# A change to a kernel

A Trainium2 kernel in raw Bass. Each change is traced through the code before it is run; then its result is given, and at the end why.

## The inputs

From the reference program:

~~~python
D_MODEL = 1024
BATCH = 1
SEQ = 512
DEPTH = 2
DEC_BATCH = 8
DEC_SEQ = 16
PAST_LEN = 256
CHUNK = 64
HEAD_DIM = 64
N_MLSTM_HEADS = 4
N_ATT_HEADS = 8
N_POOL_GROUPS = 4
POOL_GROUP_DIM = 64
POOL_WINDOWS = (2, 4, 8, 16)
POOL_HIST = 15
D_MLSTM = N_MLSTM_HEADS * HEAD_DIM
D_ATT = N_ATT_HEADS * HEAD_DIM
D_POOL = N_POOL_GROUPS * POOL_GROUP_DIM
D_MIX = D_MLSTM + D_ATT + D_POOL
N_IDX_HEADS = 4
D_IDX = 64
TOPK_MAX = 256
IDX_QBLK = 32
N_BUCKETS = 32
MAX_DISTANCE = 128
D_FF = 2816
N_EXPERTS = 8
TOP_K = 2
D_FF_EXPERT = 1408
N_DENSE = (DEPTH + 1) // 2
N_MOE = DEPTH // 2
D_IN = 4 * D_MLSTM + 2 * N_MLSTM_HEADS + 3 * D_ATT + N_IDX_HEADS * D_IDX + D_IDX + N_IDX_HEADS + D_POOL
FORGET_BIAS = 3.0
EPS = 1e-6
kernel_name = 'hybrid_streaming_mlstm_dsa_pool_step'
_drawn_inputs = setup_inputs
def setup_inputs(seed: int = 0) -> dict:
    key = jax.random.key(seed)
    keys = list(jax.random.split(key, 40))
    counter = [0]
    def nrm(shape, scale=1.0):
        k = keys[counter[0]]
        counter[0] += 1
        return jax.random.normal(k, shape, jnp.float32) * scale
    D = D_MODEL
    inputs = {
        'x_prompt': nrm((BATCH, SEQ, D)),
        'x_sample': nrm((DEC_BATCH, DEC_SEQ, D)),
        'c_prompt': nrm((BATCH, D)),
        'c_sample': nrm((DEC_BATCH, D)),
        'cache_k': nrm((DEPTH, DEC_BATCH, PAST_LEN, N_ATT_HEADS, HEAD_DIM)),
        'cache_v': nrm((DEPTH, DEC_BATCH, PAST_LEN, N_ATT_HEADS, HEAD_DIM)),
        'cache_kidx': nrm((DEPTH, DEC_BATCH, PAST_LEN, D_IDX)),
        'state_C': nrm((DEPTH, DEC_BATCH, N_MLSTM_HEADS, HEAD_DIM, HEAD_DIM), 0.5),
        'state_n': nrm((DEPTH, DEC_BATCH, N_MLSTM_HEADS, HEAD_DIM)),
        'state_m': nrm((DEPTH, DEC_BATCH, N_MLSTM_HEADS)),
        'state_pool': nrm((DEPTH, DEC_BATCH, POOL_HIST, D_POOL)),
        'rel_bias': nrm((N_BUCKETS, N_ATT_HEADS), 0.5),
        'norm_g': 1.0 + nrm((DEPTH, 2, D), 0.02),
        'w_ada': nrm((DEPTH, D, 6 * D), 0.5 * D ** -0.5),
        'b_ada': nrm((DEPTH, 6 * D), 0.02),
        'w_in': nrm((DEPTH, D, D_IN), D ** -0.5),
        'b_gates': jnp.concatenate([nrm((DEPTH, N_MLSTM_HEADS), 0.1),
                                    FORGET_BIAS + nrm((DEPTH, N_MLSTM_HEADS), 0.1)], axis=-1),
        'w_pool': nrm((DEPTH, N_POOL_GROUPS, POOL_GROUP_DIM, POOL_GROUP_DIM), POOL_GROUP_DIM ** -0.5),
        'pool_scale': 1.0 + nrm((DEPTH, D_POOL), 0.02),
        'w_out': nrm((DEPTH, D_MIX, D), D_MIX ** -0.5),
        'w1': nrm((N_DENSE, D, D_FF), D ** -0.5),
        'w3': nrm((N_DENSE, D, D_FF), D ** -0.5),
        'w2': nrm((N_DENSE, D_FF, D), D_FF ** -0.5),
        'w_router': nrm((N_MOE, D, N_EXPERTS), D ** -0.5),
        'b_router': nrm((N_MOE, N_EXPERTS), 0.01),
        'we1': nrm((N_MOE, N_EXPERTS, D, D_FF_EXPERT), D ** -0.5),
        'we3': nrm((N_MOE, N_EXPERTS, D, D_FF_EXPERT), D ** -0.5),
        'we2': nrm((N_MOE, N_EXPERTS, D_FF_EXPERT, D), D_FF_EXPERT ** -0.5),
        'final_g': 1.0 + nrm((D,), 0.02),
    }
    return inputs
def setup_inputs(seed=0):
    import zlib
    import numpy as np
    out = dict(_drawn_inputs(seed))
    spreads = {}
    factors = {'pool_scale': 4.941, 'b_router': 5.067, 'final_g': 2.933}
    for name, (base, spread) in spreads.items():
        noise = np.random.default_rng([zlib.crc32(name.encode()), seed]).standard_normal(out[name].shape)
        drawn = base * np.exp(spread * noise) if base else spread * noise
        out[name] = __import__('jax').numpy.asarray(drawn.astype(out[name].dtype))
    for name, factor in factors.items():
        out[name] = (out[name] * factor).astype(out[name].dtype)
    return out
~~~

## The kernel

This version passes the check below. Parts that the changes do not touch are left out, as marked.

~~~python
import math
from contextlib import ExitStack
import numpy as np
import concourse.bass as bass
from concourse import mybir
P = 128
D = 1024
KD = D // P
TP = 512
NB, TS = 8, 16
T = TP + NB * TS
NT = T // P
NTP = TP // P
DEPTH = 2
PAST = 256
NH, HD = 8, 64
# ... lines 17 to 20 left out
KEYS_S = PAST + TS
SEL_P = min(256, TP // 4)
SEL_S = min(256, KEYS_S // 4)
# ... lines 24 to 29 stand in the diff
MARK = -3e38
SCALE = HD ** -0.5
NBUK = 32
NREL = 640
# ... lines 34 to 36 left out
NSLOT = 4
SLOT = 2816
Z_CHUNKS = ["mq", "mk", "mo", "mv", "iq", "ik", "aq0", "aq1", "ak0", "ak1", "av0", "av1", "pu"]
OUT_CHUNKS = 4
W2_CHUNKS = [2, 2, 2, 1, 1]
EXPERT_CHUNKS = NF + len(W2_CHUNKS)
# ... lines 43 to 50 left out
def shape_constants():
# ... lines 52 to 56 left out
    c["causal"] = np.stack([caus, np.where(own, caus, NEG)], 1).astype(np.float32)
    c["batch_of"] = (p[:, None] // TS == np.arange(NB)).astype(np.float32)
    c["batch_row"] = np.broadcast_to((p[None, :] // TS == np.arange(NB)[:, None]).reshape(1, -1),
# ... lines 60 to 66 stand in the diff
    c["restart"] = np.broadcast_to(rst, (MH, PADS)).copy()
    rel = np.arange(NREL) - (TP - 1)
    half, exact = NBUK // 2, NBUK // 4
    n = np.abs(rel)
# ... lines 71 to 85 left out
class Tally:
    def __init__(self):
        self.count, self.step, self.i, self.start = {}, {}, None, {}
    def add(self, name, n=1):
        self.count[name] = self.count.get(name, 0) + n
# ... lines 91 to 93 left out
        if self.i is None or name not in self.step:
            return c
        return self.i * self.step[name] + (c - self.first * self.step[name])
    def enter(self, i, steps, first=0):
        self.i, self.step, self.first = i, steps, first
        self.start = dict(self.count)
    def leave(self, trips):
        for name, c in self.count.items():
            used = c - self.start.get(name, 0)
            assert used == self.step.get(name, 0), (name, used, self.step.get(name))
            self.count[name] = c + used * (trips - 1)
        self.i = None
def z_units():
    out, b = [], 0
    for q, chunk in enumerate(Z_CHUNKS):
# ... lines 109 to 116 left out
            b += 2
        if chunk == "ik":
            for t in range(NT):
# ... lines 120 to 126 stand in the diff
    AX = mybir.AxisListType.X
    ctx = ExitStack()
    with ctx:
        def sb(name, shape):
            return ctx.enter_context(nc.sbuf_tensor(name, shape, F32))
        def sem(name):
            return ctx.enter_context(nc.semaphore(name))
        def along(ap, axis, n):
            u = ap.unsqueeze(axis)
            s = list(u.shape)
            s[axis] = n
            return u.broadcast_to(s)
        XT = sb("residual_t", [P, KD, T])
        HT = sb("hidden_t", [P, KD, T])
        MIX = sb("mix_t", [P, KD, T])
        WR = sb("weight_ring", [P, NSLOT, SLOT])
        MOD = sb("modulation_t", [P, DEPTH, 6 * KD, 1 + NB])
        VEC = sb("vectors_t", [P, 2 * P])
        ident = sb("ident", [P, P])
        ones = sb("ones", [P, P])
# ... lines 147 to 157 left out
        REG = sb("region", [P, 16400])
        TMP = sb("scratch", [P, 4750])
        V_ADA, V_NORM, V_FIN, V_POOL = 0, DEPTH * 6 * KD, P, P + KD
        def carver(t):
            at = [0]
            def carve(*shape, parts=P):
                n = int(np.prod(shape))
                v = t[0:parts, at[0]:at[0] + n]
                at[0] += n
                assert at[0] <= t.shape[1], at[0]
                names = "abcd"[:len(shape)]
                if len(shape) > 1:
                    v = v.rearrange(f"p ({' '.join(names)}) -> p {' '.join(names)}",
                                    **{k: s for k, s in zip(names[1:], shape[1:])})
                return v
            return carve
# ... lines 174 to 178 left out
        MQ, MK = r(2, T), r(2, T)
        IQ, IK = r(2, T), r(T)
        AV = r(NT, NH * HD)
        MVA = r(NT, MH, HD + 1)
        MO = r(NT, MH * HD)
# ... lines 184 to 190 stand in the diff
        CT9 = r(KD, 1 + NB)
        restart = carver(MIX[:, 0:2, :].rearrange("p k t -> p (k t)"))(PADS, parts=MH)
        batch_row = carver(SEL[:, :])(NB, P)
        h = carver(HTf)
# ... lines 195 to 227 left out
        KOUT, KIO, PUO = h(2, NH * HD), h(NT, HD), h(2, 2 * P)
        g = carver(TMP)
        RS, NT2, NTS = g(T), g(2, T), g(P)
# ... lines 231 to 239 stand in the diff
        stage_done = sem("stage_done")
        act_link, dve_link = sem("act_link"), sem("dve_link")
        weights_in = [sem(f"weights_in{s}") for s in range(NSLOT)]
        weights_used = sem("weights_used")
        x_in, consts_in, bias_out, bias_in = sem("x_in"), sem("consts_in"), sem("bias_out"), sem("bias_in")
        silu_c_ready, bias_row_ready = sem("silu_c_ready"), sem("bias_row_ready")
        squares_ready, root_ready = sem("squares_ready"), sem("root_ready")
        scaled_ready, modulated = sem("scaled_ready"), sem("modulated")
        state_in, state_out = sem("state_in"), sem("state_out")
        forget_abs_ready, softplus_ready = sem("forget_abs_ready"), sem("softplus_ready")
        exponents_ready, gates_ready, decay_rows_ready = sem("exponents_ready"), sem("gates_ready"), sem("decay_rows_ready")
        tokens_ready = sem("tokens_ready")
        masked_q_ready = sem("masked_q_ready")
        intra_logs_ready = sem("intra_logs_ready")
        max_rows_ready, decays_log_ready, decays_ready = sem("max_rows_ready"), sem("decays_log_ready"), sem("decays_ready")
        pool_rows_ready = sem("pool_rows_ready")
        intra_ready, key_weights_ready, h_ready, state_ready = sem("intra_ready"), sem("key_weights_ready"), sem("h_ready"), sem("state_ready")
        kidx_in, kidx_t_ready = sem("kidx_in"), sem("kidx_t_ready")
        relu_ready, relu_used = sem("relu_ready"), sem("relu_used")
        bias_head_in = [sem("bias_head_in0"), sem("bias_head_in1")]
        bias_head_used = sem("bias_head_used")
        logits_ready, exp_ready, probs_ready, pv_done = sem("logits_ready"), sem("exp_ready"), sem("probs_ready"), sem("pv_done")
        q_blocks_ready = sem("q_blocks_ready")
        kv_in = [sem("kv_in0"), sem("kv_in1")]
        kv_t_done, k_t_ready = sem("kv_t_done"), sem("k_t_ready")
# ... lines 265 to 272 stand in the diff
        UNITS = z_units()
        STATE_INS = 16 * 6
        STATE_OUTS = 2 * 16 * 3
        tiles = lambda t: slice(t * P, (t + 1) * P)
        SAMPLE = slice(TP, T)
# ... lines 278 to 282 left out
        ctx.enter_context(nc.allow_non_contiguous_dma(reason="a few rows of gate biases and states"))
        block = ctx.enter_context(nc.Block())
        @block.sync
        def _(sp):
            n = Tally()
            slots = Tally()
            def chunk(parts):
                q = slots.count.get("q", 0)
                slots.count["q"] = q + 1
                before = n.add("weights_used") - NSLOT
                if q >= NSLOT:
                    sp.wait_ge(weights_used, before)
                for dst, src in parts(WR[:, q % NSLOT, :]):
                    sp.dma_start(dst, src).then_inc(weights_in[q % NSLOT], 16)
            def rows(w):
                return w.rearrange("(k p) n -> p k n", p=P)
            def cols(w, spans):
                total = sum(s[1] for s in spans)
                def parts(slot):
# ... lines 302 to 308 left out
            sp.dma_start(XIN[:, 0:NTP, :], a["x_prompt"].rearrange("a (t p) d -> p (a t) d", p=P)).then_inc(x_in, 16)
            sp.dma_start(XIN[:, NTP, :], a["x_sample"].rearrange("b t d -> (b t) d")).then_inc(x_in, 16)
            for l in range(DEPTH):
                w = a["w_ada"][l, :, :].rearrange("(k p) (m n) -> m p k n", p=P, n=D)
                first = 0
                if l == 0:
                    first = 1
                    for part in range(4):
                        chunk(cols(w[0, :, :, :], [(256 * part, 256)]))
                with sp.Fori(first, 6) as i:
                    n.enter(i, {"weights_used": 4}, first)
                    q0 = slots.count.get("q", 0)
# ... lines 321 to 325 left out
            for l in range(DEPTH):
# ... lines 327 to 332 left out
                             "ik": [(C_IK, HD), (C_IK, HD), (C_MI, 8), (C_IW, 4)]}[name]
                    chunk(cols(w, spans))
# ... lines 335 to 341 stand in the diff
                    if l % 2 == 0:
                        w1, w3 = (a[x][l // 2, :, :].rearrange("(k p) (e n) -> e p k n", p=P, e=2) for x in ("w1", "w3"))
                        w2 = a["w2"][l // 2, :, :].rearrange("(e k p) n -> e p k n", p=P, e=2)
# ... lines 345 to 351 stand in the diff
                            return [(view[:, :, 0, :], w1[:, :, tiles(f)]), (view[:, :, 1, :], w3[:, :, tiles(f)])]
                        chunk(up)
                    at = 0
# ... lines 355 to 362 stand in the diff
                for dst, src in pairs:
                    pool.dma_start(dst, src).then_inc(s, 16)
            def after(stage):
                pool.wait_ge(stage_done, 3 * (STAGES.index(stage) + 1))
            load(consts_in,
# ... lines 368 to 371 left out
                 (ROWS[0:V_NORM, 0, :], a["b_ada"].rearrange("l (k p) -> (l k) p", p=P)),
                 (ROWS[V_NORM:P, 0, :], a["norm_g"].rearrange("l i (k p) -> (l i k) p", p=P)),
# ... lines 374 to 379 stand in the diff
            for hd in range(NH):
                load(bias_in, (BS[hd * TS:(hd + 1) * TS, :],
                               bass.AP(bias_rows.tensor, hd * P * NREL + TP - 1 - PAST, [[NREL - 1, TS], [1, KEYS_S]])))
            for l in range(DEPTH):
# ... lines 384 to 427 left out
                for t in range(NT):
                    pool.wait_ge(k_rows_ready, l * NT + t + 1)
                    dst = (o["new_k_prompt"][l, 0, tiles(t), :, :].rearrange("t h d -> t (h d)") if t < NTP
# ... lines 431 to 437 left out
                for b in range(NB):
                    load(tok_out, (o["new_pool_sample"][l, b, :, :], PUO[(b + 1) * TS - HIST:(b + 1) * TS, 1, :]))
                if l % 2:
                    after(f"norm2_{l}")
# ... lines 442 to 448 stand in the diff
                    dst = (o["y_prompt"][0, tiles(t), half * TP:(half + 1) * TP] if t < NTP
                           else o["y_sample"].rearrange("b t d -> (b t) d")[:, half * TP:(half + 1) * TP])
                    load(y_out[(2 * t + half) % 4], (dst, YO[:, (2 * t + half) % 4, :]))
# ... lines 452 to 456 left out
                pool.wait_ge(k_rows_out[s], 16 * K_ROWS[s] * DEPTH)
        @block.tensor
# ... lines 459 to 464 stand in the diff
            def take(s, inc=1):
                wait(s, n.add(s.name, inc))
            def claim(*banks):
                for b in banks:
                    if holder[b]:
# ... lines 470 to 476 stand in the diff
                    holder[b] = done
                return done
            def mm(out, lhsT, rhs, first, last):
                return nc.tensor.matmul(out, lhsT, rhs, start=first, stop=last)
            def tr(out, in_):
                k = in_.shape[0]
                return nc.tensor.transpose(out, in_, ident[0:k, 0:k])
            def free_weights(ins):
                if release[0]:
                    ins.then_inc(weights_used, 1)
                    release[0] = False
            def arrived(q, dmas=1):
                take(weights_in[q % NSLOT], 16 * dmas)
            def stage(name):
                pe.drain().then_inc(stage_done, 1)
# ... lines 492 to 498 stand in the diff
            for k in range(KD):
                b = 2 * (k % 4)
# ... lines 501 to 511 left out
            wait(silu_c_ready, 1)
# ... lines 513 to 563 left out
            for l in range(DEPTH):
# ... lines 565 to 684 left out
                unit = 0
# ... lines 686 to 818 left out
                q += OUT_CHUNKS
                pe.drain().then_inc(weights_used, 1)
                release[0] = False
# ... lines 822 to 845 stand in the diff
                        arrivals[weights_in[(q + j) % NSLOT].name] += 32 if j < NF else 16
                    n.enter(i, {"act_drained": NF, "dve_drained": NF + KD, "ffn_act_ready": NF, **arrivals})
                    loop_starts()
# ... lines 849 to 899 left out
        def _(act):
            n = Tally()
            def take(s, inc=1):
                act.wait_ge(s, n.add(s.name, inc))
            def func(out, in_, f, **kw):
                return nc.scalar.activation(out, in_, f, **kw)
            def copy(out, in_):
                return func(out, in_, ACT.Copy)
            def drained(ins):
                ins.then_inc(act_drained, 1)
            def link(ins):
                ins.then_inc(act_link, 1)
                take(act_link)
            def also(s):
                act.drain().then_inc(s, 1)
            def stage(name):
                act.drain().then_inc(stage_done, 1)
                act.wait_ge(stage_done, 3 * (STAGES.index(name) + 1))
# ... lines 918 to 947 left out
            for l in range(DEPTH):
# ... lines 949 to 951 left out
                for kind, chunk, name, part, banks, who in UNITS:
# ... lines 953 to 956 left out
                    if kind == "f":
                        dst = {"mq": MQ[:, part, 0:TP], "mk": MK[:, part, 0:TP], "iq": IQ[:, part, 0:TP], "ik": IK[:, 0:TP],
# ... lines 959 to 1001 left out
                unit = 0
# ... lines 1003 to 1056 left out
                for half in range(2):
                    at = slice(half * HD, (half + 1) * HD)
                    scale = lambda k: VEC[at, V_POOL + 2 * l + k:V_POOL + 2 * l + k + 1]
                    for k in range(2):
                        take(for_act)
                        drained(func(MIX[at, 6 + k, 0:TP], PS[at, 1 + 2 * half + k, :], ACT.Identity, scale=scale(k)))
                    take(for_act)
                    func(MIX[at, 6, SAMPLE], PS[at, 5 + half, 0:P], ACT.Identity, scale=scale(0))
                    drained(func(MIX[at, 7, SAMPLE], PS[at, 5 + half, P:2 * P], ACT.Identity, scale=scale(1)))
# ... lines 1066 to 1073 left out
                stage(f"out{l}")
                for s in range(2):
                    act.wait_ge(k_rows_out[s], 16 * K_ROWS[s] * (l + 1))
# ... lines 1077 to 1094 stand in the diff
                        take(for_act)
                        take(silu_used)
                        func(SG[:, f % 2, 0:TP], PS[:, 4 * (f % 2), :], ACT.Silu)
                        drained(func(SG[:, f % 2, SAMPLE], PS[:, 4 * (f % 2) + 1, 0:P], ACT.Silu))
# ... lines 1099 to 1111 left out
        def _(dve):
            n = Tally()
            v = nc.vector
            def take(s, inc=1):
                dve.wait_ge(s, n.add(s.name, inc))
            def link(ins):
                ins.then_inc(dve_link, 1)
                take(dve_link)
            def drained(ins, then_read=False):
                ins.then_inc(dve_drained, 1)
                k = n.add("dve_drained")
                if then_read:
                    dve.wait_ge(dve_drained, k)
            def also(s):
                dve.drain().then_inc(s, 1)
            def stage(name):
                dve.drain().then_inc(stage_done, 1)
                dve.wait_ge(stage_done, 3 * (STAGES.index(name) + 1))
            def copy(out, in_):
                return v.tensor_copy(out, in_)
            def tt(out, x, y, op):
                return v.tensor_tensor(out, x, y, op)
            def stt(out, x, s, y, op0, op1):
                return v.scalar_tensor_tensor(out=out, in0=x, scalar=s, in1=y, op0=op0, op1=op1)
# ... lines 1136 to 1175 left out
            for l in range(DEPTH):
# ... lines 1177 to 1181 left out
                for kind, chunk, name, part, banks, who in UNITS:
# ... lines 1183 to 1186 left out
                    if kind == "f":
# ... lines 1188 to 1190 left out
                        dst = {"mq": MQ[:, part, SAMPLE], "mk": MK[:, part, SAMPLE], "iq": IQ[:, part, SAMPLE], "ik": IK[:, SAMPLE],
# ... lines 1192 to 1306 left out
                unit = 0
                for t in (1, 2, 3, NTP):
# ... lines 1309 to 1321 left out
                    count = SEL_P if t < NTP else SEL_S
# ... lines 1323 to 1413 left out
                drained(copy(KIO[:, :, :], PS[:, 2, 0:NT * HD].rearrange("p (t d) -> p t d", t=NT)))
# ... lines 1415 to 1430 left out
                for s in range(2):
                    dve.wait_ge(k_rows_out[s], 16 * K_ROWS[s] * (l + 1))
# ... lines 1433 to 1439 stand in the diff
                    drained(tt(RLG[:, :, 0:NE], PS[:, 0, 0:NT * NE].rearrange("p (t e) -> p t e", t=NT),
                               along(BRB[:, :], 1, NT), ALU.add), True)
                    for t in range(NT):
                        ins = v.max(TT8[:, t, :], RLG[:, t, 0:NE])
                    link(ins)
                    tt(E2[:, :], TT8[:, :, 1], TT8[:, :, 0], ALU.subtract).then_inc(pair_diff_ready, 1)
# ... lines 1446 to 1450 left out
                    for t in range(NT):
                        ins = v.match_replace(RM2[:, t, :], RU8[:, t, :], RM1[:, t, :], MARK)
                    link(ins)
# ... lines 1454 to 1469 stand in the diff
                with dve.Fori(0, trips) as i:
                    n.enter(i, {"banks_for_dve": NF + KD, "dve_drained": NF + KD, "silu_ready": NF, "ffn_act_ready": NF})
                    for f in range(NF):
                        b = 4 * (f % 2) + 2
# ... lines 1474 to 1482 stand in the diff
                    for m in range(KD):
                        b = 2 * (m % 4)
                        take(for_dve)
                        tt(MIX[:, m, 0:TP], MIX[:, m, 0:TP], PS[:, b, :], ALU.add)
                        drained(tt(MIX[:, m, SAMPLE], MIX[:, m, SAMPLE], PS[:, b + 1, 0:P], ALU.add))
# ... lines 1488 to 1502 left out
def kernel(**inputs):
# ... lines 1504 to 1509 left out
    for name in _INS:
        x = _np.ascontiguousarray(inputs[name])
        arrays[f"in_{name}"] = x
# ... lines 1513 to 1522 stand in the diff
~~~

## The check

Each version is built for the chip and then run in the instruction-level simulator with its race detector on. The run must end, and the outputs must be finite and agree with the reference within bounds. A version can fail by a data race, a semaphore race, a deadlock, NaN or inf, wrong values, a read of memory that it has not written, or a refusal by the build. The simulator fills memory that was never written with NaN and refuses most reads of bytes that still belong to an earlier tile.

## Change 1, to the kernel above

~~~diff
--- before.py
+++ after.py
@@ -24,6 +24,9 @@
 FE = 1408
 NF = FE // P
 NE = 8
+PASS = 256
+MAX_PASSES = NE + 2 * T // PASS
+NW = PASS // P
 EPS = 1e-6
 NEG = -1e30
 INADM = -2e38
@@ -60,7 +63,10 @@
                                      (P, NB * P)).astype(np.float32).reshape(P, NB, P).copy()
     c["spread"] = (own_spread()).astype(np.float32)
     c["delta4"] = np.broadcast_to(np.eye(MH)[:, :, None], (MH, MH, P)).astype(np.float32).copy()
-    c["sel8"] = np.broadcast_to(np.eye(NE)[:, :, None], (NE, NE, P)).astype(np.float32).copy()
+    c["before"] = (p[:, None] < p[None, :]).astype(np.float32)
+    c["pass_numbers"] = np.arange(16, dtype=np.float32)[None, :]
+    c["token_ids"] = (p[:, None] + P * np.arange(NT)[None, :]).astype(np.float32)
+    c["no_tokens"] = np.zeros((MAX_PASSES * PASS, 1), np.int32)
     rst = np.ones(PADS, np.float32)
     rst[0:TP:P] = 0
     rst[TP::TS + 1] = 0
@@ -120,7 +126,8 @@
                 out.append(("t", q, "small", t, (b % 8,), "dve"))
                 b += 1
     return out
-def build(nc, a, c, o, bias_rows):
+def build(nc, a, c, o, d):
+    bias_rows = d["bias_rows"]
     F32 = mybir.dt.float32
     ACT = mybir.ActivationFunctionType
     ALU = mybir.AluOpType
@@ -184,7 +191,11 @@
         PUP, PUS = r(2, HIST + TP), r(2, NB, HIST + TS)
         SM = r(NT, 12)
         r = carver(REG)
-        ACTT, CB, SG = r(NF, T), r(NE, T), r(2, T)
+        ACTT, SG = r(NF, T), r(2, T)
+        r = carver(REG)
+        GR, XG, ACTM, YB, SGM, HRB = r(NW, D), r(KD, PASS), r(NF, PASS), r(NW, D), r(2, PASS), r(NT, D)
+        r = carver(REG)
+        YA, YC = r(2, D), r(2, D)
         r = carver(REG)
         XIN, CIN, ROWS = r(NT, D), r(D, parts=1 + NB), r(2, P)
         BROW, BUK, RBT = r(NH, NREL), r(NREL, parts=NBUK), r(NH, parts=NBUK)
@@ -231,9 +242,17 @@
         g = carver(TMP)
         RLG, RM1, RM2, RMK = g(NT, 16), g(NT, 16), g(NT, 16), g(NT, 8)
         TT8, RT8, RU8, E2, GA, GB = g(NT, 8), g(NT, 8), g(NT, 8), g(NT), g(NT), g(NT)
-        COMB, BRB, WRT, COMBT, SEL8 = g(NT, NE), g(NE), g(KD, NE), g(T, parts=NE), g(NE, P, parts=NE)
+        BRB, WRT, BEFORE, PNUM, TOKF = g(NE), g(KD, NE), g(P), g(16, parts=1), g(NT)
+        MS, SLOT_OF, S1F, S2F = g(NT, NE), g(NT, NE), g(NT), g(NT)
+        CNT, NPASS, CUM, OFF, ETAB = g(NE), g(NE), g(NE), g(NE), g(16, NE, parts=1)
+        ETABF, CMB = g(16, parts=1), g(4, P)
         g = carver(TMP)
         YO = g(4, TP)
+        I32 = mybir.dt.int32
+        SLOT1, SLOT2, TOKI = (ctx.enter_context(nc.sbuf_tensor(x, [P, NT], I32)) for x in ("slot1", "slot2", "token_ids"))
+        PASSES = ctx.enter_context(nc.sbuf_tensor("passes", [1, 32], I32))
+        IDX = ctx.enter_context(nc.sbuf_tensor("pass_tokens", [P, NW], I32))
+        NOTE = ctx.enter_context(nc.sbuf_tensor("wait_carriers", [P, 2], F32))
         PS = ctx.enter_context(nc.psum_tensor("banks", [P, 8, 512], F32))
         for_act, for_dve = sem("banks_for_act"), sem("banks_for_dve")
         act_drained, dve_drained = sem("act_drained"), sem("dve_drained")
@@ -265,8 +284,16 @@
         pool_in, pooled_ready = sem("pool_in"), sem("pooled_ready")
         k_rows_ready, tok_out = sem("k_rows_ready"), sem("tok_out")
         k_rows_out = [sem("k_rows_out0"), sem("k_rows_out1")]
-        router_in, pair_diff_ready, pair_exp_ready, comb_ready = sem("router_in"), sem("pair_diff_ready"), sem("pair_exp_ready"), sem("comb_ready")
+        router_in, pair_diff_ready, pair_exp_ready = sem("router_in"), sem("pair_diff_ready"), sem("pair_exp_ready")
         silu_ready, silu_used, ffn_act_ready = sem("silu_ready"), sem("silu_used"), sem("ffn_act_ready")
+        slots_clear, slots_out, h_rows_ready, h_rows_out = sem("slots_clear"), sem("slots_out"), sem("h_rows_ready"), sem("h_rows_out")
+        masks_ready, slots_ready = sem("masks_ready"), sem("slots_ready")
+        moe_for_act, moe_for_dve = sem("moe_banks_for_act"), sem("moe_banks_for_dve")
+        moe_act_drained, moe_dve_drained = sem("moe_act_drained"), sem("moe_dve_drained")
+        pass_tokens_in, gathered_in, gathered_used = sem("pass_tokens_in"), sem("gathered_in"), sem("gathered_used")
+        moe_y_ready, moe_y_out, spare_filled = sem("moe_y_ready"), sem("moe_y_out"), sem("spare_filled")
+        pair_in = [sem("pair_in0"), sem("pair_in1")]
+        first_scaled, pair_summed, pair_used = sem("first_scaled"), sem("pair_summed"), sem("pair_used")
         y_rows_ready = sem("y_rows_ready")
         y_out = [sem(f"y_out{s}") for s in range(4)]
         K_ROWS = (3, 2)
@@ -335,7 +362,11 @@
                 w = rows(a["w_out"][l, :, :])
                 for part in range(OUT_CHUNKS):
                     chunk(cols(w, [(256 * part, 256)]))
-                trips = 2 if l % 2 == 0 else NE
+                if l % 2:
+                    sp.wait_ge(slots_ready, l // 2 + 1)
+                    trips = sp.value_load(PASSES[0:1, 0:1], min_val=NE, max_val=MAX_PASSES)
+                else:
+                    trips = 2
                 with sp.Fori(0, trips) as i:
                     n.enter(i, {"weights_used": EXPERT_CHUNKS})
                     q0 = slots.count["q"]
@@ -345,7 +376,8 @@
                     else:
                         w1, w3, w2 = (a[x][l // 2, :, :, :].rearrange("e (k p) n -> e p k n", p=P)
                                       for x in ("we1", "we3", "we2"))
-                    w1, w3, w2 = (x[bass.ds(i, 1), :, :, :].rearrange("e p k n -> p (e k) n") for x in (w1, w3, w2))
+                    e = sp.value_load(PASSES[0:1, bass.ds(i + 1, 1)], min_val=0, max_val=NE - 1) if l % 2 else i
+                    w1, w3, w2 = (x[bass.ds(e, 1), :, :, :].rearrange("e p k n -> p (e k) n") for x in (w1, w3, w2))
                     for f in range(NF):
                         def up(slot, f=f):
                             view = slot[:, 0:KD * 2 * P].rearrange("p (k w n) -> p k w n", w=2, n=P)
@@ -355,8 +387,8 @@
                     for blocks in W2_CHUNKS:
                         chunk(cols(w2, [(at, blocks * P)]))
                         at += blocks * P
-                    slots.count["q"] = q0 + EXPERT_CHUNKS * trips
-                    n.leave(trips)
+                    slots.count["q"] = q0 + EXPERT_CHUNKS * 2
+                    n.leave(2)
         @block.gpsimd
         def _(pool):
             def load(s, *pairs):
@@ -374,6 +406,7 @@
                  (ROWS[0:KD, 1, :], a["final_g"].rearrange("(k p) -> k p", p=P)),
                  (ROWS[KD:KD + 2 * DEPTH, 1, :], a["pool_scale"].rearrange("l (k p) -> (l k) p", p=P)),
                  (BUK[:, :], c["bucket"]), (RBT[:, :], a["rel_bias"]))
+            load(slots_clear, (d["token_of_slot"], c["no_tokens"]))
             pool.wait_ge(bias_row_ready, 1)
             load(bias_out, (bias_rows.rearrange("h p i -> p h i"), BROW[:, :, :]))
             pool.wait_ge(bias_out, 16)
@@ -442,7 +475,43 @@
                     load(router_in,
                          (WRT[:, :, :], a["w_router"][l // 2, :, :].rearrange("(k p) e -> p k e", p=P)),
                          (BRB[:, :], a["b_router"][l // 2:l // 2 + 1, :].broadcast_to([P, NE])),
-                         (SEL8[:, :, :], c["sel8"]))
+                         (BEFORE[:, :], c["before"]), (PNUM[:, :], c["pass_numbers"]), (TOKF[:, :], c["token_ids"]))
+                    for t in range(NT):
+                        pool.wait_ge(h_rows_ready, t + 1)
+                        load(h_rows_out, (d["h_rows"][tiles(t), :], HRB[:, t, :]))
+                    extra = d["y_rows"][NE * PASS:MAX_PASSES * PASS, :].rearrange("(r t p) n -> r p t n", t=NT, p=P)
+                    load(spare_filled, *((extra[r, :, :, :], HRB[:, :, :]) for r in range((MAX_PASSES - NE) * NW // NT)))
+                    pool.wait_ge(slots_clear, 16)
+                    pool.wait_ge(slots_ready, 1)
+                    for t in range(NT):
+                        for slot in (SLOT1, SLOT2):
+                            pool.indirect_dma_start(
+                                d["token_of_slot"], bass.IndirectOffsetOnAxis(ap=slot[:, t:t + 1], axis=0),
+                                TOKI[:, t:t + 1], None, bounds_check=MAX_PASSES * PASS - 1).then_inc(slots_out, 16)
+                    pool.wait_ge(slots_out, 16 * 2 * NT)
+                    pool.wait_ge(h_rows_out, 16 * NT)
+                    passes = pool.value_load(PASSES[0:1, 0:1], min_val=NE, max_val=MAX_PASSES)
+                    by_slot = d["token_of_slot"].rearrange("(i s p) o -> i p (s o)", s=NW, p=P)
+                    with pool.Fori(0, passes) as i:
+                        pool.wait_ge(gathered_used, i * 2 + 1)
+                        pool.dma_start(IDX[:, :], by_slot[bass.ds(i, 1), :, :].rearrange("i p s -> p (i s)"))\
+                            .then_inc(pass_tokens_in, 16)
+                        pool.wait_ge(pass_tokens_in, i * 16 + 16)
+                        nc.gpsimd.tensor_tensor(NOTE[:, 0:1], TOKF[:, 0:1], TOKF[:, 0:1], ALU.add).then_inc(gathered_used, 1)
+                        for part in range(NW):
+                            pool.indirect_dma_start(
+                                GR[:, part, :], None, d["h_rows"],
+                                bass.IndirectOffsetOnAxis(ap=IDX[:, part:part + 1], axis=0),
+                                bounds_check=T - 1).then_inc(gathered_in, 16)
+                    after(f"ffn{l}")
+                    for t in range(NT):
+                        if t >= 2:
+                            pool.wait_ge(pair_used, t - 1)
+                        for dst, slot in ((YA, SLOT1), (YC, SLOT2)):
+                            pool.indirect_dma_start(
+                                dst[:, t % 2, :], None, d["y_rows"],
+                                bass.IndirectOffsetOnAxis(ap=slot[:, t:t + 1], axis=0),
+                                bounds_check=MAX_PASSES * PASS - 1).then_inc(pair_in[t % 2], 16)
             for t in range(NT):
                 for half in range(2):
                     pool.wait_ge(y_rows_ready, 2 * t + half + 1)
@@ -459,6 +528,7 @@
         def _(pe):
             n = Tally()
             holder = [None] * 8
+            signals = {"act": (for_act, act_drained), "dve": (for_dve, dve_drained)}
             release = [False]
             def wait(s, value):
                 pe.wait_ge(s, value)
@@ -470,7 +540,7 @@
                         wait(*holder[b])
                         holder[b] = None
             def hand(ins, who, *banks):
-                ready, drained = (for_act, act_drained) if who == "act" else (for_dve, dve_drained)
+                ready, drained = signals[who]
                 ins.then_inc(ready, 1)
                 done = (drained, n.add(drained.name))
                 for b in banks:
@@ -492,7 +562,7 @@
                 wait(stage_done, 3 * (STAGES.index(name) + 1))
             def loop_starts():
                 holder[:] = [None] * 8
-                for s in (act_drained, dve_drained):
+                for _, s in signals.values():
                     wait(s, n.value(s.name))
             wait(consts_in, 16 * CONST_LOADS)
             wait(x_in, 32)
@@ -822,24 +892,100 @@
                 stage(f"out{l}")
                 norm(f"norm2_{l}")
                 if l % 2:
-                    take(router_in, 48)
-                    claim(0)
                     for t in range(NT):
+                        for half in range(2):
+                            b = 4 + (2 * t + half) % 4
+                            claim(b)
+                            for k in range(4):
+                                ins = tr(PS[:, b, tiles(k)], HT[:, 4 * half + k, tiles(t)])
+                            hand(ins, "act", b)
+                        if t == 0:
+                            take(router_in, 80)
+                            claim(0)
+                            for u in range(NT):
+                                for k in range(KD):
+                                    ins = mm(PS[:, 0, u * NE:(u + 1) * NE], HT[:, k, tiles(u)], WRT[:, k, :],
+                                             k == 0, k == KD - 1)
+                            hand(ins, "dve", 0)
+                    take(masks_ready)
+                    claim(1)
+                    for t in range(NT):
+                        out = PS[:, 1, t * NE:(t + 1) * NE]
+                        for u in range(t):
+                            mm(out, ones[:, :], MS[:, u, :], u == 0, False)
+                        mm(out, BEFORE[:, :], MS[:, t, :], t == 0, True)
+                    for u in range(NT):
+                        ins = mm(PS[:, 1, 64:64 + NE], ones[:, :], MS[:, u, :], u == 0, u == NT - 1)
+                    hand(ins, "dve", 1)
+                stage(f"route{l}")
+                if l % 2:
+                    signals.update(act=(moe_for_act, moe_act_drained), dve=(moe_for_dve, moe_dve_drained))
+                    holder[:] = [None] * 8
+                    passes = pe.value_load(PASSES[0:1, 0:1], min_val=NE, max_val=MAX_PASSES)
+                    with pe.Fori(0, passes) as i:
+                        arrivals = {w.name: 0 for w in weights_in}
+                        for j in range(EXPERT_CHUNKS):
+                            arrivals[weights_in[(q + j) % NSLOT].name] += 32 if j < NF else 16
+                        n.enter(i, {"moe_act_drained": 1 + NF + 2 * len(W2_CHUNKS), "moe_dve_drained": 1 + NF,
+                                    "ffn_act_ready": NF, "gathered_in": 16 * NW, **arrivals})
+                        take(gathered_in, 16 * NW)
                         for k in range(KD):
-                            ins = mm(PS[:, 0, t * NE:(t + 1) * NE], HT[:, k, tiles(t)], WRT[:, k, :], k == 0, k == KD - 1)
-                    hand(ins, "dve", 0)
-                    take(comb_ready)
-                    claim(1, 2)
+                            for part in range(NW):
+                                ins = tr(PS[:, k // 2, (k % 2) * PASS + part * P:(k % 2) * PASS + (part + 1) * P],
+                                         GR[:, part, tiles(k)])
+                            if k == 3:
+                                first = hand(ins, "act", 0, 1)
+                        second = hand(ins, "dve", 2, 3)
+                        pe.drain().then_inc(gathered_used, 1)
+                        wait(*first)
+                        wait(*second)
+                        for f in range(NF):
+                            arrived(q + f, 2)
+                            Wf = WR[:, (q + f) % NSLOT, 0:KD * 2 * P].rearrange("p (k w n) -> p k w n", w=2, n=P)
+                            for which, who in ((0, "act"), (1, "dve")):
+                                b = (2 * f + which) % 8
+                                claim(b)
+                                for k in range(KD):
+                                    ins = mm(PS[:, b, 0:PASS], Wf[:, k, which, :], XG[:, k, :], k == 0, k == KD - 1)
+                                    if k == 0 and which == 0:
+                                        free_weights(ins)
+                                hand(ins, who, b)
+                            release[0] = True
+                        unit = 2 * NF
+                        for j, blocks in enumerate(W2_CHUNKS):
+                            arrived(q + NF + j)
+                            Wf = WR[:, (q + NF + j) % NSLOT, 0:NF * blocks * P].rearrange("p (f n) -> p f n", n=blocks * P)
+                            for part in range(NW):
+                                b = unit % 8
+                                unit += 1
+                                claim(b)
+                                for f in range(NF):
+                                    if j == 0 and part == 0:
+                                        take(ffn_act_ready)
+                                    ins = mm(PS[:, b, 0:blocks * P], ACTM[:, f, tiles(part)], Wf[:, f, :],
+                                             f == 0, f == NF - 1)
+                                    if f == 0 and part == 0:
+                                        free_weights(ins)
+                                hand(ins, "act", b)
+                            release[0] = True
+                        pe.drain().then_inc(weights_used, 1)
+                        release[0] = False
+                        loop_starts()
+                        n.leave(2)
+                    signals.update(act=(for_act, act_drained), dve=(for_dve, dve_drained))
+                    stage(f"ffn{l}")
                     for t in range(NT):
-                        ins = tr(PS[0:NE, 1 + t // NTP, (t % NTP) * P:(t % NTP + 1) * P], COMB[:, t, :])
-                    wait(*hand(ins, "act", 1, 2))
-                    for e in range(NE):
-                        b = 2 * (e % 4)
-                        claim(b, b + 1)
-                        mm(PS[:, b, :], SEL8[:, e, :], COMBT[:, 0:TP], True, True)
-                        hand(mm(PS[:, b + 1, 0:P], SEL8[:, e, :], COMBT[:, SAMPLE], True, True), "act", b, b + 1)
-                stage(f"route{l}")
-                trips = NE if l % 2 else 2
+                        take(pair_summed)
+                        for half in range(2):
+                            b = 2 * (t % 2) + half
+                            claim(b)
+                            for k in range(4):
+                                ins = tr(PS[:, b, tiles(k)], YA[:, t % 2, tiles(4 * half + k)])
+                            hand(ins, "dve", b)
+                        pe.drain().then_inc(pair_used, 1)
+                    stage(f"resid{l}")
+                    continue
+                trips = 2
                 with pe.Fori(0, trips) as i:
                     arrivals = {w.name: 0 for w in weights_in}
                     for j in range(EXPERT_CHUNKS):
@@ -1077,18 +1223,51 @@
                 act.wait_ge(tok_out, 16 * TOK_OUTS * (l + 1))
                 norm(f"norm2_{l}", lambda k: mod(l, 4, k)[:, 0:1], lambda k: mod(l, 3, k)[:, 0:1])
                 if l % 2:
+                    for t in range(NT):
+                        for half in range(2):
+                            take(for_act)
+                            drained(copy(HRB[:, t, half * TP:(half + 1) * TP], PS[:, 4 + (2 * t + half) % 4, :]))
+                        also(h_rows_ready)
                     take(pair_diff_ready)
                     func(E2[:, :], E2[:, :], ACT.Exp).then_inc(pair_exp_ready, 1)
-                    take(for_act)
-                    copy(COMBT[:, 0:TP], PS[0:NE, 1, :])
-                    drained(copy(COMBT[:, SAMPLE], PS[0:NE, 2, 0:P]))
-                    for e in range(NE):
-                        b = 2 * (e % 4)
-                        take(for_act)
-                        copy(CB[:, e, 0:TP], PS[:, b, :])
-                        drained(copy(CB[:, e, SAMPLE], PS[:, b + 1, 0:P]))
+                    act.drain().then_inc(moe_y_out, 16)
                 stage(f"route{l}")
-                trips = NE if l % 2 else 2
+                if l % 2:
+                    passes = act.value_load(PASSES[0:1, 0:1], min_val=NE, max_val=MAX_PASSES)
+                    y_of = d["y_rows"].rearrange("(i s p) n -> i p s n", s=NW, p=P)
+                    with act.Fori(0, passes) as i:
+                        n.enter(i, {"moe_banks_for_act": 1 + NF + NW * len(W2_CHUNKS), "silu_used": NF})
+                        take(moe_for_act)
+                        copy(XG[:, 0:2, :].rearrange("p k t -> p (k t)"), PS[:, 0, :])
+                        copy(XG[:, 2:4, :].rearrange("p k t -> p (k t)"), PS[:, 1, :]).then_inc(moe_act_drained, 1)
+                        for f in range(NF):
+                            take(moe_for_act)
+                            take(silu_used)
+                            func(SGM[:, f % 2, :], PS[:, 2 * f % 8, 0:PASS], ACT.Silu).then_inc(moe_act_drained, 1)
+                            also(silu_ready)
+                        act.wait_ge(moe_y_out, i * 16 + 16)
+                        unit, at = 2 * NF, 0
+                        for blocks in W2_CHUNKS:
+                            for part in range(NW):
+                                take(moe_for_act)
+                                copy(YB[:, part, at:at + blocks * P], PS[:, unit % 8, 0:blocks * P]).then_inc(moe_act_drained, 1)
+                                unit += 1
+                            at += blocks * P
+                        also(moe_y_ready)
+                        act.wait_ge(spare_filled, 16 * (MAX_PASSES - NE) * NW // NT)
+                        act.wait_ge(moe_y_ready, i + 1)
+                        act.dma_start(y_of[bass.ds(i, 1), :, :, :].rearrange("i p s n -> p (i s) n"), YB[:, :, :])\
+                            .then_inc(moe_y_out, 16)
+                        n.leave(2)
+                    act.wait_ge(moe_y_out, passes * 16 + 16)
+                    copy(NOTE[:, 1:2], TOKF[:, 0:1])
+                    stage(f"ffn{l}")
+                    for t in range(NT):
+                        take(pair_in[t % 2], 32)
+                        func(YA[:, t % 2, :], YA[:, t % 2, :], ACT.Identity, scale=GA[:, t:t + 1]).then_inc(first_scaled, 1)
+                    stage(f"resid{l}")
+                    continue
+                trips = 2
                 with act.Fori(0, trips) as i:
                     n.enter(i, {"banks_for_act": NF, "silu_used": NF})
                     for f in range(NF):
@@ -1433,7 +1612,7 @@
                 dve.wait_ge(tok_out, 16 * TOK_OUTS * (l + 1))
                 norm(f"norm2_{l}", lambda k: mod(l, 4, k)[:, 1:], lambda k: mod(l, 3, k)[:, 1:])
                 if l % 2:
-                    dve.wait_ge(router_in, 48 * (l // 2 + 1))
+                    dve.wait_ge(router_in, 80 * (l // 2 + 1))
                     for x in (RLG, RT8, RU8):
                         link(v.memset(x[:, :, :], MARK))
                     take(for_dve)
@@ -1454,16 +1633,73 @@
                     v.tensor_scalar(RMK[:, :, :], RM2[:, :, 0:NE], MARK, None, ALU.is_equal)
                     link(v.tensor_scalar(RM2[:, :, NE:], RM1[:, :, 0:NE], MARK, None, ALU.is_equal))
                     take(pair_exp_ready)
-                    tt(RMK[:, :, :], RMK[:, :, :], RM2[:, :, NE:], ALU.subtract)
+                    link(tt(RMK[:, :, :], RMK[:, :, :], RM2[:, :, NE:], ALU.subtract))
+                    tt(MS[:, :, :], RMK[:, :, :], RM2[:, :, NE:], ALU.add).then_inc(masks_ready, 1)
                     link(v.tensor_scalar(GA[:, :], E2[:, :], 1.0, None, ALU.add))
                     link(v.reciprocal(GA[:, :], GA[:, :]))
                     link(tt(GB[:, :], GA[:, :], E2[:, :], ALU.mult))
-                    tt(COMB[:, :, :], RM2[:, :, NE:], along(GA[:, :], 2, NE), ALU.mult)
-                    link(tt(RMK[:, :, :], RMK[:, :, :], along(GB[:, :], 2, NE), ALU.mult))
-                    tt(COMB[:, :, :], COMB[:, :, :], RMK[:, :, :], ALU.add).then_inc(comb_ready, 1)
-                v.memset(MIX[:, :, :], 0.0)
+                    take(for_dve)
+                    copy(SLOT_OF[:, :, :], PS[:, 1, 0:NT * NE].rearrange("p (t e) -> p t e", t=NT))
+                    drained(copy(CNT[:, :], PS[:, 1, 64:64 + NE]), True)
+                    link(v.tensor_scalar(NPASS[:, :], CNT[:, :], float(PASS), 1.0, ALU.is_gt, ALU.add))
+                    link(v.tensor_scalar(CNT[:, :], CNT[:, :], float(2 * PASS), None, ALU.is_gt))
+                    link(tt(NPASS[:, :], NPASS[:, :], CNT[:, :], ALU.add))
+                    link(v.tensor_tensor_scan(CUM[:, :], ones[:, 0:NE], NPASS[:, :], 0.0, ALU.mult, ALU.add))
+                    link(tt(OFF[:, :], CUM[:, :], NPASS[:, :], ALU.subtract))
+                    link(v.tensor_scalar(OFF[:, :], OFF[:, :], float(PASS), None, ALU.mult))
+                    link(tt(SLOT_OF[:, :, :], SLOT_OF[:, :, :], along(OFF[:, :], 1, NT), ALU.add))
+                    tt(RM1[:, :, 0:NE], SLOT_OF[:, :, :], RM2[:, :, NE:], ALU.mult)
+                    link(tt(RM1[:, :, NE:], SLOT_OF[:, :, :], RMK[:, :, :], ALU.mult))
+                    v.reduce_sum(S1F[:, :], RM1[:, :, 0:NE], AX)
+                    v.reduce_sum(S2F[:, :], RM1[:, :, NE:], AX)
+                    link(tt(ETAB[:, :, :], along(CUM[0:1, :], 1, 16), along(PNUM[:, :], 2, NE), ALU.is_le))
+                    link(v.reduce_sum(ETABF[:, :], ETAB[:, :, :], AX))
+                    link(v.tensor_scalar(ETABF[:, :], ETABF[:, :], float(NE - 1), None, ALU.min))
+                    copy(PASSES[:, 0:1], CUM[0:1, NE - 1:NE])
+                    copy(PASSES[:, 1:17], ETABF[:, :])
+                    copy(SLOT1[:, :], S1F[:, :])
+                    copy(SLOT2[:, :], S2F[:, :])
+                    copy(TOKI[:, :], TOKF[:, :])
+                    also(slots_ready)
+                    v.memset(CMB[:, 0, 0:1], 0.0).then_inc(gathered_used, 1)
+                else:
+                    v.memset(MIX[:, :, :], 0.0)
                 stage(f"route{l}")
-                trips = NE if l % 2 else 2
+                if l % 2:
+                    passes = dve.value_load(PASSES[0:1, 0:1], min_val=NE, max_val=MAX_PASSES)
+                    with dve.Fori(0, passes) as i:
+                        n.enter(i, {"moe_banks_for_dve": 1 + NF, "silu_ready": NF})
+                        take(moe_for_dve)
+                        copy(XG[:, 4:6, :].rearrange("p k t -> p (k t)"), PS[:, 2, :])
+                        copy(XG[:, 6:8, :].rearrange("p k t -> p (k t)"), PS[:, 3, :]).then_inc(moe_dve_drained, 1)
+                        for f in range(NF):
+                            take(silu_ready)
+                            take(moe_for_dve)
+                            tt(ACTM[:, f, :], SGM[:, f % 2, :], PS[:, (2 * f + 1) % 8, 0:PASS], ALU.mult).then_inc(moe_dve_drained, 1)
+                            also(ffn_act_ready)
+                            also(silu_used)
+                        n.leave(2)
+                    stage(f"ffn{l}")
+                    for t in range(NT):
+                        take(pair_in[t % 2], 32)
+                        take(first_scaled)
+                        stt(YA[:, t % 2, :], YC[:, t % 2, :], GB[:, t:t + 1], YA[:, t % 2, :], ALU.mult, ALU.add)\
+                            .then_inc(pair_summed, 1)
+                        for half in range(2):
+                            ks = slice(4 * half, 4 * half + 4)
+                            take(for_dve)
+                            src = PS[:, 2 * (t % 2) + half, :].rearrange("p (k t) -> p k t", k=4)
+                            gates = MOD[:, l, 5 * KD + 4 * half:5 * KD + 4 * half + 4, :]
+                            if t < NTP:
+                                ins = tt(CMB[:, :, :], src, gates[:, :, 0:1].broadcast_to([P, 4, P]), ALU.mult)
+                            else:
+                                ins = tt(CMB[:, :, :].rearrange("p k (b t) -> p k b t", t=TS),
+                                         src.rearrange("p k (b t) -> p k b t", t=TS), along(gates[:, :, 1:], 3, TS), ALU.mult)
+                            drained(ins, True)
+                            link(tt(XT[:, ks, tiles(t)], XT[:, ks, tiles(t)], CMB[:, :, :], ALU.add))
+                    stage(f"resid{l}")
+                    continue
+                trips = 2
                 if l == 0:
                     v.memset(NTS[:, 0:1], 0.0).then_inc(silu_used, 1)
                     v.memset(NTS[:, 1:2], 0.0).then_inc(silu_used, 1)
@@ -1474,9 +1710,7 @@
                         take(silu_ready)
                         take(for_dve)
                         tt(ACTT[:, f, 0:TP], SG[:, f % 2, 0:TP], PS[:, b, :], ALU.mult)
-                        drained(tt(ACTT[:, f, SAMPLE], SG[:, f % 2, SAMPLE], PS[:, b + 1, 0:P], ALU.mult), bool(l % 2))
-                        if l % 2:
-                            tt(ACTT[:, f, :], ACTT[:, f, :], CB[:, bass.ds(i, 1), :].rearrange("p e t -> p (e t)"), ALU.mult)
+                        drained(tt(ACTT[:, f, SAMPLE], SG[:, f % 2, SAMPLE], PS[:, b + 1, 0:P], ALU.mult))
                         also(ffn_act_ready)
                         n.add("ffn_act_ready")
                         also(silu_used)
@@ -1513,10 +1747,13 @@
         a[name] = nc.dram_tensor(f"in_{name}", x.shape, _mybir.dt.from_np(x.dtype), kind="ExternalInput").ap()
     for name, x in shape_constants().items():
         arrays[f"const_{name}"] = x
-        c[name] = nc.dram_tensor(f"const_{name}", x.shape, _mybir.dt.float32, kind="ExternalInput").ap()
+        c[name] = nc.dram_tensor(f"const_{name}", x.shape, _mybir.dt.from_np(x.dtype), kind="ExternalInput").ap()
     for name, shape in _OUTS:
         o[name] = nc.dram_tensor(f"out_{name}", shape, _mybir.dt.float32, kind="ExternalOutput").ap()
-    bias_rows = nc.dram_tensor("bias_rows", (NH, P, NREL), _mybir.dt.float32, kind="Internal").ap()
-    build(nc, a, c, o, bias_rows)
+    f32, i32 = _mybir.dt.float32, _mybir.dt.int32
+    d = {name: nc.dram_tensor(name, shape, dt, kind="Internal").ap() for name, shape, dt in (
+        ("bias_rows", (NH, P, NREL), f32), ("h_rows", (T, D), f32), ("y_rows", (MAX_PASSES * PASS, D), f32),
+        ("token_of_slot", (MAX_PASSES * PASS, 1), i32))}
+    build(nc, a, c, o, d)
     r = _run(nc, [arrays], core_ids=[0])
     return tuple(r.results[0][f"out_{name}"] for name, _ in _OUTS)
~~~

### Trace

1. Hunks in order.
- Constants: PASS=256, MAX_PASSES=8+1280//256=13, NW=2.
- Constant inputs: `sel8` goes; `before`, `pass_numbers`, `token_ids` and int32 `no_tokens` come.
- `build` takes `d`.
- REG: CB goes; GR, XG, ACTM, YB, SGM, HRB, and YA/YC are carved from offset 0.
- TMP: COMB, COMBT and SEL8 go; masks, slots, counts and CMB come. New int32 tensors, and NOTE.
- About twenty semaphores come; `comb_ready` goes.
- SP: dynamic trip count, expert number from PASSES.
- Pool: row dump, spare fill, scatter, per-pass gather, pair gather.
- PE, ACT, DVE: routing ranks, a dynamic pass loop on `moe_*` semaphores, then a combine.
- DRAM: h_rows, y_rows and token_of_slot.

2. Space. REG: 2048+2048+2816+2048+512+5120=14592 words of 16400. TMP: 415+221+90+32+128+16+512=1414 of 4750. The new standalone tensors are a few hundred bytes; a full SBUF sum cannot be formed because allocations are left out.

3. Do the new TMP tiles collide with norm2 scratch (RS 0..640, NT2 to 1920)? The router loads follow `after(f"norm2_{l}")`. DVE waits `router_in` 80 = 5 loads x 16, and PE takes 80. ACT and Pool read TOKF only after the route stage or `slots_ready`, both behind that DVE wait. Closed.

4. HRB. PE transposes tile t, half h into bank 4+(2t+h)%4; ACT copies the same bank. There are 10 hands and 10 takes. `also(h_rows_ready)` drains before Pool's wait for t+1. HRB is at words 9472..14592 and nothing after it overwrites it; YA/YC end at 4096. Earlier region use ends before `stage(f"out{l}")`, as far as printed.

5. Can routing deadlock? PE issues every transpose and the logits before `take(masks_ready)`. ACT finishes ten copies, then takes `pair_diff_ready`, which needs only the logits. DVE then gets `pair_exp_ready` and raises `masks_ready`. No cycle.

6. Ranks. lhsT BEFORE[k,m]=1 for k<m, so out[m] counts tokens strictly before m; full tiles u<t add through `ones`. For t=0 the BEFORE matmul starts the group; for t>0, u=0 does. The groups share bank 1 but run one after another on disjoint columns, so by the Trainium skill's PSUM page a later `first_mm` clears bits and leaves finished data. Totals land at 64..71. Values are small integers.

7. Pass arithmetic. NPASS=1+(cnt>256)+(cnt>512), and cnt is at most 640. The extra passes sum to under 1280/256=5, so 8..12 passes fit below 13. CUM is a running sum; OFF=(CUM-NPASS)*256. Expert of pass i is the number of CUM[e]<=i, correct for i=0 (0) and for the last pass (7). Unused table entries are clamped to 7. Each dependent DVE step has `link` or `drained(...,True)`; unlinked pairs precede a linked later instruction. RM2's upper half is the first mask, RMK the second after subtraction, MS their sum.

8. Slots. Scatter waits `slots_clear` 16 and `slots_ready`. Ten scatters write unique slots. Are they a race? Real rows are disjoint: ranks are distinct inside an expert, and experts have separate offsets. The Trainium skill asks only for unique indices within one DMA and unshared bytes. Whether the detector models a scatter as the whole tensor is not shown. Gathers wait for 160 on `slots_out`.

9. Gather loop. `gathered_used`: DVE gives 1. Pass 0 waits 1. Pool's add and PE's drain give 2 more; pass 1 waits 3, reachable only with all three. Pass 11 waits 23. PE's increment follows its `gathered_in` wait and the transposes, so both IDX and GR are free. `pass_tokens_in` waits 16i+16 before IDX is used as offsets, and PE waits 32i+32 with two DMAs per pass; no later DMA can fill an earlier count.

10. `by_slot` groups `(s o)` with o of size 1. The result is [13,128,2] with steps 256, 1, 128, the right addresses. The builder's treatment of unit axes in a group is not printed; no fault follows.

11. PE pass. Banks 0,1 go to ACT at k==3 and 2,3 to DVE at k==7; each engine copies exactly those. `wait(*first)` and `wait(*second)` precede XG reads. f uses banks (2f, 2f+1)%8; f=10 uses 4,5. Unit 22 uses bank 6, claimed from f=7. ACT uses `unit % 8` from 22 as well. Counts: ACT 1+11+10=22 takes and increments; DVE 1+11=12; PE enters 22 and 12. `loop_starts` waits for both totals, so next-pass banks are drained.

12. XG and ACTM reuse. The next pass's XG copies wait on transposes that PE completes after the matmuls reading XG; the Trainium skill's TensorE page says matmuls complete in program order. ACTM is the same.

13. SGM reuse with NF odd. Pass i f=10 and pass i+1 f=0 both use buffer 0, while `silu_used` starts with 2 credits, so that wait alone allows the write one item early. But PE takes all 11 `ffn_act_ready` before any second-layer output, and ACT has consumed such outputs before the next Silu. `ffn_act_ready` comes after DVE's drain. Closed.

14. Weights. EXPERT_CHUNKS=16 is 4 per slot, so q%4 is stable across trips. Releases: ten in f, five in j, one drain = 16. `leave(2)` misstates the dynamic total, but l=1 is last and no printed later code takes those counts. SP reads PASSES after `slots_ready`, following DVE's drain.

15. YB output. `moe_y_out` is seeded with 16 by a drain, so pass 0 waits 16, pass 1 waits 32, the end waits 16*passes+16. Each DMA is issued only after the previous one has fully landed. The skill's DMA page says a DMA semaphore is dedicated and zero at first DMA use, and the overview gives compute increments of 1; this seed departs from both. Arithmetically every threshold is unambiguous; whether the build objects is not printed. The risk remains.

16. Spare rows. Rows 2048..3327 are 1280 = 2x640, two DMAs, and ACT waits 32 before its first store. Stores for passes 8 and up are therefore ordered after the fill, and every row is finite before the pair gathers.

17. Combine. `after(f"ffn{l}")` puts YA/YC over GR/XG after PE, ACT and DVE finish and after ACT's last store wait. Tile t=2 waits `pair_used` 1, given after PE transposed YA 0, which follows DVE's sum that read YC 0. Each `pair_in` gets 32 per use. ACT scales by GA, DVE adds YC*GB, PE transposes into banks 2(t%2)+half, and DVE reads the same banks. The sample gate is [P,4,8,16], three free axes. CMB is completed before the XT add and linked before reuse. `signals` is restored, so `for_dve` counts match: 2 in routing, 10 here. The STAGES list is left out, so "resid1" cannot be checked.

18. Weighing. Ranks, banks, semaphore thresholds and buffer reuse all close. Open points are tooling ones: the seed of `moe_y_out` (15), the detector's view of unordered scatters (8), the unit-axis group (10). The riskiest new access is the dynamic y_rows store over the spare fill, closed by `act.wait_ge(spare_filled, ...)` at 32. The forecast is a pass.

Verdict before the run: it passes the check (chance of passing: 70 in 100).

### Result

The version failed with a data race.

~~~text
RaceCondition: Single-core race (core 0)
WRITE(scratch) without proper synchronization with prior op READ(scratch) which is Pool instruction #228, but this WRITE is only synchronized with Pool instructions through #223.
Prior Instruction I-821 :  PL TensorTensor wait:S[pass_tokens_in]>=R[Pool_tmp_818] out=[dt.float32@wait_carriers_set:[[2, 128], [1, 1]]] in=[dt.float32@scratch_set+631:[[4750, 128], [1, 1]], dt.float32@scratch_set+631:[[4750, 128], [1, 1]]] op=AluOpType.add  update:S[gathered_used]++1
Current Instruction I-7954 : ACT Activation out=[dt.float32@scratch_set+512:[[4750, 128], [1, 128]]] in=[dt.float32@banks_set+512:[[4096, 128], [1, 128]], dt.float32@eps_set:[[1, 128], [1, 1]], 0.0009765625, 0] func=ActivationFunctionType.Sqrt  update:S[act_drained]++1
~~~

## Trying a fix

The message pairs Pool's `TensorTensor`, which reads scratch word 631, with a later ACT `Sqrt` that writes words 512 to 639. Word 631 is `TOKF`: 415 + 8 + 64 + 128 + 16. The writer covers the sample part of `RS`, likely in the final norm. The reader is the `NOTE` add that the change put into the pass loop. Its `gathered_used` increment is awaited only by Pool at the top of the next pass, so after the last pass nothing waits for it. The gathers issued behind it do not prove that it completed. PE's drain and the add each give one increment, so the total is `passes * 2 + 1`. Pool has to wait for that before the pair gathers, whose `pair_in` then carries the order to ACT and DVE.

~~~diff
--- before.py
+++ after.py
@@ -504,4 +504,5 @@
                                 bass.IndirectOffsetOnAxis(ap=IDX[:, part:part + 1], axis=0),
                                 bounds_check=T - 1).then_inc(gathered_in, 16)
+                    pool.wait_ge(gathered_used, passes * 2 + 1)
                     after(f"ffn{l}")
                     for t in range(NT):
~~~

The seed, PE's increments and Pool's increments sum exactly to the new threshold, so the wait counts the last add and leaves no increment over. PE's last drain does not depend on Pool passing it, so no deadlock follows. ACT already waits outside its loop on an expression of `passes`. The remaining risks are the build's handling of this register wait and a further race in the final output rows. Both look small. Chance of passing: 86 in 100.

The patched version passed the check.

The patched version passed, which confirms that the missing order was behind the last pass's add; it was not run on a chip. The patch cures the fault: Pool waits for that add before the pair gathers that ACT and DVE wait for. It gives up no part of the change. The code of the norm is left out, so that the writer is the final norm is inferred from its `Sqrt`, its scale of 1/1024 and the place of `RS`; the missing order itself stands in the message and the printed lines. The same wait directly after that line would serve too.

## Why change 1 failed

The deciding rule comes from the message: a write needs synchronization with the prior read's instruction. A semaphore of a DMA issued later on the same queue does not stand in for the completion of the Pool compute instruction in front of it, unless Pool waited for that instruction or drained before it issued the DMA.

Before the change, the printed Pool code reached the scratch only through DMAs with semaphores of their own. The stage barrier, which leaves Pool out, then ordered the compute engines that reuse these bytes.

On a chip (not run), a late read would only spoil NOTE, which no printed line reads, and cannot damage RS. Only the checker objects.

The trace in hindsight. Step 3 went wrong. It asked whether the TMP tiles collide with the scratch of norm2, noted "RS 0..640", showed that the loads come after `norm2`, and closed. It never asked about a norm that comes after the pass loop, where the same RS bytes are written again. Step 2 had already formed the sum that contains the place of TOKF.

Step 9 counted the waits on `gathered_used` correctly (1, 3, ..., 23 for pass 11) but stopped at the last wait. The total after 12 passes is 25, so two increments are never waited for, one of them the Pool add's. Step 17 quoted `after(f"ffn{l}")`, which makes Pool wait for the other engines and tells them nothing about Pool. `stage` counts three engines, `3 * (STAGES.index(name) + 1)`, and Pool is not among them.

Step 18 repeated the error when it said that semaphore thresholds and buffer reuse all close. The open points it listed (the `moe_y_out` seed, the scatters, the unit axis) remain in the patched version, so none of them makes the check fail.

To carry over. When a change adds a compute instruction on an engine outside the stage barrier, find who waits for its last completion in the final loop trip, and check every later reuse of the bytes it reads or writes, even for a dummy operand.
